# A change to a kernel

A Trainium2 kernel in raw Bass. Each change is traced through the code before it is run; then its result is given, and at the end why.

## The inputs

From the reference program:

~~~python
D_MODEL = 1024
BATCH = 1
SEQ = 256
DEPTH = 2
HEAD_DIM = 64
A_WIDTH = D_MODEL // 2
A_HEADS = A_WIDTH // HEAD_DIM
DILATED_BRANCHES = ((128, 1), (512, 4), (2048, 16))
BLOCK = 128
B_WIDTH = D_MODEL // 2
B_GROUPS = 4
B_GROUP_CH = B_WIDTH // B_GROUPS
CHUNK = 128
C_WIDTH = D_MODEL // 2
CONV_WIDTH = 31
D_WIDTH = D_MODEL // 2
D_HEADS = D_WIDTH // HEAD_DIM
N_BUCKETS = 32
MAX_DISTANCE = 2048
N_GROUPS = 4
EXPERTS_PER_GROUP = 4
N_EXPERTS = N_GROUPS * EXPERTS_PER_GROUP
EXPERT_TOP_K = 2
D_EXPERT = D_MODEL // 2
EPS = 1e-6
NEG = -1e30
N_EVEN = (DEPTH + 1) // 2
N_ODD = DEPTH // 2
DEPTH_2 = 1
GRID_W = 64
D_A = D_MODEL
A_BLOCKS = 16
A_BW = D_A // A_BLOCKS
CONV_W = 4
RG_C = 8.0
N_HEADS = 16
D_B = N_HEADS * HEAD_DIM
WIN_R = 8
WIN_C = 16
IN_SPLITS = (D_A, D_A, D_B, D_B, D_B, D_B, D_MODEL, D_MODEL)
IN_COLS = sum(IN_SPLITS)
_drawn_inputs = setup_inputs
def setup_inputs(seed=0):
    out = dict(first_inputs(seed))
    for name, value in second_inputs(seed + 1).items():
        if name != "x":
            out[name + "_2"] = value
    return out
def setup_inputs(seed=0):
    import zlib
    import numpy as np
    out = dict(_drawn_inputs(seed))
    spreads = {}
    factors = {'ev_gmlp_ln_g': 3.842,
     'ev_gmlp_ln_b': 8.0,
     'ev_b_s': 2.827,
     'od_b_dw': 7.937,
     'od_conv_ln_g': 2.678,
     'od_conv_ln_b': 8.0,
     'moe_b_group': 8.0,
     'moe_b_router': 8.0,
     'g_pre_2': 3.391,
     'b_r_f_2': 50.764,
     'b_i_f_2': 29.635,
     'b_r_b_2': 59.419,
     'b_i_b_2': 29.833,
     'rpb_2': 8.0,
     'g_final_2': 8.53,
     'conv_b_2': 4.234}
    for name, (base, spread) in spreads.items():
        noise = np.random.default_rng([zlib.crc32(name.encode()), seed]).standard_normal(out[name].shape)
        drawn = base * np.exp(spread * noise) if base else spread * noise
        out[name] = __import__('jax').numpy.asarray(drawn.astype(out[name].dtype))
    for name, factor in factors.items():
        out[name] = (out[name] * factor).astype(out[name].dtype)
    return out
~~~

## The kernel

This version passes the check below. Parts that the changes do not touch are left out, as marked.

~~~python
from contextlib import ExitStack
import numpy as np
import concourse.bass as bass
from concourse import mybir
F32 = mybir.dt.float32
BF16 = mybir.dt.bfloat16
I32 = mybir.dt.int32
ALU = mybir.AluOpType
ACT = mybir.ActivationFunctionType
AX = mybir.AxisListType.X
P = 128
D = 1024
KT = D // P
S = 256
# ... lines 15 to 35 left out
K_ID, K_GE, K_LT, K_ONE, K_NEG, K_NAM, K_IOTA, K_W = 0, 128, 256, 384, 512, 640, 704, 832
# ... lines 37 to 92 left out
def program(nc, a, out):
    ctx = ExitStack()
    with ctx:
        named = {}
        def sem(name):
            if name not in named:
                named[name] = ctx.enter_context(nc.semaphore(name))
            return named[name]
# ... lines 101 to 125 left out
        ps = [ctx.enter_context(nc.psum_tensor(f"bank{n}", [P, 512], F32)) for n in range(8)]
# ... lines 127 to 194 left out
        ident = kc[:, K_ID:K_ID + P]
        ge = kc[:, K_GE:K_GE + P]
        lt = kc[:, K_LT:K_LT + P]
        ones = kc[:, K_ONE:K_ONE + P]
# ... lines 199 to 306 left out
        def _(sp):
# ... lines 308 to 351 left out
        def _(pe):
# ... lines 353 to 392 left out
                if t:
                    mm.then_inc(unit_done if b else bank_full[k0], 1)
            def quarter_by_token(name, lhs, q):
                b, part = divmod(q, 2)
                if q == 0:
                    held[name] = weights()
                k0 = bank_of(name, b)
                for k in range(4 * part, 4 * part + 4):
                    mm = pe.matmul(ps[k0][:, :], lhs[:, k, b * P:(b + 1) * P], held[name][:, k, :],
                                   start=(k == 0), stop=(k == KT - 1))
                if part:
                    mm.then_inc(unit_done if b else bank_full[k0], 1)
            def by_token(name, lhs, middle=lambda: None, order=range(KT), arrived=lambda b, k: None):
                w = weights()
                for b in range(TT):
                    if b:
                        middle()
                    k0 = bank_of(name, b)
                    for i, k in enumerate(order):
                        arrived(b, k)
                        mm = pe.matmul(ps[k0][:, :], lhs[:, k, b * P:(b + 1) * P], w[:, k, :],
                                       start=(i == 0), stop=(i == KT - 1))
                    mm.then_inc(unit_done if b else bank_full[k0], 1)
            def group_main(group, parts=range(4)):
                bank, side = group_bank(group), group // 6
                for r in parts:
                    if r == 0 and group in (0, 6):
                        pe.wait_ge(sem("setup_ready"), 4 if group else 1)
                    elif r == 0:
                        pe.wait_ge(sem("ada_ready"), 4 * group)
                    w = weights(2048)
                    for k in (2 * r, 2 * r + 1):
                        for g in range(4):
                            mm = pe.matmul(bank[32 * g:32 * g + 32, :], c_rep[:, side, k, :],
                                           w[:, k % 2, 512 * g:512 * g + 512], start=(k == 0), stop=(k == KT - 1),
                                           tile_position=(0, 32 * g))
                    mm.then_inc(unit_done, 1)
            def group_whole(group, last):
                pe.wait_ge(sem("ada_ready"), 4 * group)
                pe.wait_ge(sem("modulation_summed"), summed_at(unit_of[f"ada{last}"]))
                part = sum_of(last)
                for g in range(4):
                    mm = pe.matmul(group_bank(group)[32 * g:32 * g + 32, :], ones[:, 0:32],
# ... lines 436 to 441 stand in the diff
                for c in range(4):
                    mm = pe.matmul(ps[4][:, 4 * c:4 * c + 4], part[:, c * P:(c + 1) * P], one_of_32,
                                   start=True, stop=True)
                mm.then_inc(sem("ada_cols_full"), 1)
            def last_columns():
                pe.wait_ge(sem("ada_ready"), 28)
                for n in (28, 29):
                    pe.wait_ge(sem("modulation_summed"), summed_at(unit_of[f"ada{n}"]))
                    part = sum_of(n)
                    for c in range(4):
                        o = 4 * (n - 28) + c
                        mm = pe.matmul(ps[4][:, o:o + 1], part[:, c * P:(c + 1) * P], ones[:, 0:1],
                                       start=True, stop=True)
                mm.then_inc(sem("ada_cols_full"), 1)
            def gate_row(name, b):
                if b == 0:
                    pe.wait_ge(sem("diag_ready"), "BD".index(name[-1]) + 1)
                k0 = bank_of(name, b)
                pe.matmul(ps[k0][:, :], ones, gate_diag[:, b * 512:(b + 1) * 512], start=True, stop=True)\
                  .then_inc(bank_full[k0], 1)
            def turn_x():
                pe.wait_ge(sem("xn_ready_act"), 1)
                pe.wait_ge(sem("xn_ready_dve"), 1)
                for b in range(4):
                    for k in (2 * b, 2 * b + 1):
                        for t in range(TT):
                            o = (k % 2) * S + t * P
                            mm = pe.transpose(ps[b][:, o:o + P], xn[:, t, k * P:(k + 1) * P], ident)
                    mm.then_inc(sem("turned"), 1)
            def turn_half(r, t, part):
                for k in range(4 * part, 4 * part + 4):
                    mm = pe.transpose(turned_bank(r, t, part)[:, k % 4 * P:k % 4 * P + P],
                                      xn[:, t, k * P:(k + 1) * P], ident)
                return mm
            def turn_tile(r, t):
                no = r - 1
                pe.wait_ge(sem("xn_dve"), 2 * no + t + 1)
                if t == 1:
                    pe.wait_ge(sem("xn_act"), no + 1)
                for part in range(2):
                    turn_half(r, t, part).then_inc(sem("tile_turned"), 1)
            def state_there(r):
                def arrived(k):
                    if r == 0:
                        engine, n = ("dve" if k % 4 >= 2 else "act"), 2 * (k // 4) + (k % 2 if k else 1)
                    else:
                        engine, n = ("act", k) if k < 4 else ("dve", k - 4)
                    pe.wait_ge(sem(f"hT_{engine}"), 4 * r + n + 1)
                return arrived
            def turn_rows(which, blocks):
                rows_wait(pe, which)
                for n, rows in blocks:
                    mm = pe.transpose(ps[5][:, n * P:n * P + rows], stage[0:rows, n, :], ident[0:rows, 0:rows])
                mm.then_inc(sem("cv_full"), 1)
            pe.wait_ge(sem("kc_loaded"), 16)
            turn_rows("urgent", ((0, P),))
            group_main(0, (0,))
            pe.wait_ge(sem("onehot_loaded"), 32)
            pe.wait_ge(sem("constants_ready"), 1)
            pe.matmul(ps[7][0:8, 0:384], rel_ext[0:64, :], onehot[0:64, :], start=True, stop=True)\
              .then_inc(sem("setup_full"), 1)
# ... lines 503 to 515 stand in the diff
                ks, qs = ([v[64 * half:64 * half + 64, p, :] for half in range(2)] for v in (kT, qT))
                for half in range(2):
                    pe.matmul(ps[6 + half][:, 0:S], qs[half][:, P:S], ks[half], start=True, stop=True)
                for half in range(2):
                    pe.matmul(ps[6 + half][:, S:S + P], qs[half][:, 0:P], ks[half][:, 0:P], start=True, stop=True)\
                      .then_inc(sem("scores_full"), 1)
            def stick_scores(p):
                pe.wait_ge(sem("o_taken"), 8 if p < 3 else 10)
                banks = [stick_bank(2 * p + half) for half in range(2)]
                ks, qs = ([v[64 * half:64 * half + 64, p, :] for half in range(2)] for v in (kT, qT))
                for half in range(2):
                    pe.matmul(banks[half][:, 0:S], ks[half][:, 0:P], qs[half], start=True, stop=True)
                for half in range(2):
                    pe.matmul(banks[half][:, S:S + P], ks[half][:, P:S], qs[half][:, P:S], start=False, stop=True,
                              skip_group_check=True).then_inc(sem("scores_full"), 1)
            def stick_sums(p):
                for h in (2 * p, 2 * p + 1):
                    pe.wait_ge(sem("probs_ready"), 8 + h + 1)
                    sp_h, bank = sp_sb[:, h % 4, :], stick_bank(h)
                    pe.matmul(bank[:, 0:S], neg_ge, sp_h[:, 0:S], start=False, stop=True, skip_group_check=True)
                    pe.matmul(bank[:, S:S + P], neg_ge, sp_h[:, S:S + P], start=False, stop=True,
                              skip_group_check=True)
                    pe.matmul(bank[:, P:S], neg_ones, sp_h[:, S:S + P], start=False, stop=True,
                              skip_group_check=True).then_inc(sem("probsT_full"), 1)
            def stick_values(p):
                pe.wait_ge(sem("probsT_ready"), 8 + 2 * p + 2)
                bank = stick_bank(2 * p)
                outs = [bank[64 * half:64 * half + 64, 0:S] for half in range(2)]
                vs = [v_tok[:, :, 64 * (2 * p + half):64 * (2 * p + half) + 64] for half in range(2)]
                for half in range(2):
                    pe.matmul(outs[half], vs[half][:, 0, :], att_sb[:, half, 0:S], start=True, stop=True)
                for half in range(2):
                    mm = pe.matmul(outs[half][:, P:S], vs[half][:, 1, :], att_sb[:, half, S:S + P], start=False, stop=True,
                                   skip_group_check=True)
                mm.then_inc(sem("o_full"), 2)
            def pair_scores(p):
                if p:
                    pe.wait_ge(sem("max_ready"), 8 + 2 * p)
                for t in range(TT):
                    for half in range(2):
                        q, k = (v[64 * half:64 * half + 64, p % 4, :] for v in (qT, kT))
                        mm = pe.matmul(ps[6 + half][:, t * S:(t + 1) * S], q[:, t * P:(t + 1) * P], k,
                                       start=True, stop=True)
                        if t:
                            mm.then_inc(sem("scores_full"), 1)
            def turn_near(h):
# ... lines 562 to 567 left out
                for m, blk in enumerate((p[:, 0:P], p[:, S:S + P], p[:, P:S], p[:, S + P:2 * S])):
                    mm = pe.transpose(ps[5][:, m * P:(m + 1) * P], blk, ident)
                mm.then_inc(sem("probsT_full"), 1)
            def pair_values(p):
# ... lines 572 to 575 left out
                        c = 64 * (2 * p % 8 + half)
                        mm = pe.matmul(ps[4][64 * half:64 * half + 64, 0:S], v_tok[:, t, c:c + 64],
                                       near_prT[half][:, t * S:(t + 1) * S], start=(t == 0), stop=(t == TT - 1),
                                       skip_group_check=True)
                mm.then_inc(sem("o_full"), 2)
            def turn(h):
                pe.wait_ge(sem("probs_ready"), h + 1)
                if h % 2:
                    pe.wait_ge(sem("probsT_ready"), h)
                elif h:
                    pe.wait_ge(sem("o_taken"), h)
                p = pr[:, h % 2, :]
                for m, blk in enumerate((p[:, S:S + P], p[:, 0:P], p[:, P:S])):
                    mm = pe.transpose(ps[5][:, m * P:(m + 1) * P], blk, ident)
                mm.then_inc(sem("probsT_full"), 1)
            def values(p):
                pe.wait_ge(sem("probsT_ready"), 2 * p + 2)
                outs = [ps[5][64 * half:64 * half + 64, 0:S] for half in range(2)]
                vs = [v_tok[:, :, 64 * (2 * p + half):64 * (2 * p + half) + 64] for half in range(2)]
                for half in range(2):
                    pe.matmul(outs[half], vs[half][:, 0, :], dilated_prT[half][:, 0:S], start=True, stop=True)
                for half in range(2):
                    mm = pe.matmul(outs[half][:, P:S], vs[half][:, 1, :], dilated_prT[half][:, S:S + P], start=False,
                                   stop=True, skip_group_check=True)
                mm.then_inc(sem("o_full"), 2)
            def experts(layer):
                first = moe_start[layer]
                gate = ("gateB", "gateD")[layer]
                pe.wait_ge(sem("rw_loaded"), 16 * 7 * (layer + 1))
                group = ROUTED_GROUPS[layer]
                pe.wait_ge(sem("ada_ready"), 4 * group)
                for r in range(2):
                    for g in range(4):
                        state_there(2 * layer + 1)(4 * r + g)
                        mm = pe.matmul(ps[4][32 * g:32 * g + 32, 0:S], rw[:, 4 * r + g, :], hT[:, 4 * r + g, :],
                                       start=(r == 0), stop=(r == 1), tile_position=(0, 32 * g))
                mm.then_inc(sem("routing_sums_full"), 1)
                gate_row(gate, 0)
                pe.wait_ge(sem("constants_ready"), 2 * layer + 2)
                pe.wait_ge(sem("routed"), 4 * layer + 1)
                for t in range(TT):
                    mm = pe.matmul(ps[4][:, S + 20 * t:S + 20 * t + 20], logit_parts[:, t * P:(t + 1) * P], sel,
                                   start=True, stop=True)
                mm.then_inc(sem("routing_sums_full"), 1)
# ... lines 620 to 625 stand in the diff
                pe.matmul(ps[4][:, 400:416], ones, mask[:, 0, :], start=True, stop=False)
                pe.matmul(ps[4][:, 400:416], lt, mask[:, 1, :], start=False, stop=True)
                pe.matmul(ps[4][:, 416:432], ones, mask[:, 0, :], start=True, stop=False)
                pe.matmul(ps[4][:, 416:432], ones, mask[:, 1, :], start=False, stop=True)\
                  .then_inc(sem("routing_sums_full"), 1)
                group_main(group, (3,))
                def left_over():
                    pe.wait_ge(sem("ada_part_taken"), copied_at(group))
                    pe.wait_ge(sem("routed"), 4 * layer + 4)
                    pe.matmul(ps[5][:, 480:512], ones, rt[:, 576:608], start=True, stop=True)\
                      .then_inc(sem("over_full"), 1)
                def clear_sums():
                    taken(pe, gate)
                    pe.wait_ge(sem("constants_ready"), 2 * layer + 3)
                    zero = hidT[:, 0:2, :].rearrange("p a b -> p (a b)").bitcast(BF16)
                    for b in range(4):
                        mm = pe.matmul(ps[b][:, :], zero[:, 0:P], zero, start=True, stop=True, skip_group_check=True)
                def landed(m, j):
                    n = first + m
                    pe.wait_ge(loaded[n % RING], (j + (n // RING + 1)) * 16)
                done = PAIRS * layer
                def gather(j):
                    pe.wait_ge(sem("pick_ready"), j + (done + 1))
                    for b in range(2):
                        for k in range(4 * b, 4 * b + 4):
                            for t in range(TT):
                                mm = pe.matmul(ps[6 + b][:, (k % 4) * P:(k % 4 + 1) * P],
                                               xn[:, t, k * P:(k + 1) * P], pick[:, t, :],
                                               start=(t == 0), stop=(t == TT - 1))
                        mm.then_inc(sem("gather_full"), 1)
                def by_split(what, which, emit, order, ahead=None, first_uneven=None):
                    name = {n: f"{what}_{n}_of_{layer}" for n in ("rare", 1, 3, 2, "done")}
                    def usual():
                        with nc.body(name[2], valid_engines=[pe.engine]):
                            emit(2)
                            leaves = pe.br(name["done"])
                            if ahead is not None:
                                leaves.branch_hint(ahead)
                    def uneven(n):
                        with nc.body(name[n], valid_engines=[pe.engine]):
                            if n == 1 and first_uneven is not None:
                                here = first_uneven
                            else:
                                here = pe.mark_branch_hint_location()
# ... lines 670 to 683 left out
                def chunks(bank, lhs, k, m0, cut, n, start, stop):
                    s0 = (first + m0) % RING
                    for g in range(CHUNKS):
                        col, e = CHUNK * g, int(g >= n)
                        mm = pe.matmul(bank[col:col + CHUNK, :], lhs[:, k, col:col + CHUNK], ring[:, (s0 + e) % RING, cut],
                                       start=start, stop=stop, tile_position=(0, col))
                    return mm
                def gate_up(j, n):
                    pe.wait_ge(sem("x_cur_act"), j + (done + 1))
                    for bank, m0 in ((4, 0), (5, 2)):
                        landed(m0, j)
                        landed(m0 + 1, j)
                        for k in range(KT):
                            if bank == 4 and k == 4:
                                pe.wait_ge(sem("x_cur_dve"), j + (done + 1))
                            mm = chunks(ps[bank], x_cur, k, m0, slice(k * 512, k * 512 + 512), n,
# ... lines 700 to 714 left out
                def turn_hid(j):
                    pe.wait_ge(sem("hid_ready"), j + (done + 1))
                    for f in range(4):
                        mm = pe.transpose(ps[4][:, f * P:(f + 1) * P], hid.rearrange("p (a f) -> p f a", f=4)[:, f, :],
                                          ident)
                    mm.then_inc(sem("hidT_full"), 1)
                def turn_weights(j):
                    pe.wait_ge(sem("pick_g_ready"), j + (done + 1))
                    for t in range(TT):
                        mm = pe.transpose(ps[5][:, t * P:(t + 1) * P], pick_g[:, t, :], ident)
                    mm.then_inc(sem("gT_full"), 1)
                    pe.wait_ge(sem("late_ready"), layer + 1)
                    pe.reg_load(split_reg, split[0:1, layer, bass.ds(j + 1, 1)])
                    landed(4, j)
                    landed(5, j)
                    with pe.If(j < PAIRS - 1):
                        pe.wait_ge(sem("x_cur_act"), j + (done + 2))
                        pe.wait_ge(sem("x_cur_dve"), j + (done + 2))
                def down(j, n):
                    pe.wait_ge(sem("hidT_ready"), j + (done + 1))
                    for half in range(2):
                        for f in range(4):
                            mm = chunks(ps[6 + half], hidT, f, 4,
                                        slice(f * D + half * 512, f * D + half * 512 + 512), n,
                                        f == 0, f == 3)
                        if half == 0:
                            mm.then_inc(sem("down_full"), 1)
                        else:
                            mm.then_inc(unit_done, 2)
                clear_sums()
                pe.wait_ge(sem("pick_ready"), done + 1)
                pe.reg_load(split_reg, split[0:1, layer, 0:1])
                gather(0)
                left_over()
                with pe.Fori(0, PAIRS) as j:
                    which = pe.snap(split_reg)
                    pe.reg_alu(uneven_reg, split_reg, 1, ALU.bitwise_and)
                    ahead = pe.mark_branch_hint_location(uneven_reg)
                    later = []
                    by_split("gate_up", which, lambda n: gate_up(j, n), "usual first", ahead)
                    with pe.If(j > 0):
                        results(j - 1)
                    with pe.If(j < PAIRS - 1):
                        gather(j + 1)
                    turn_hid(j)
                    with pe.If(j > 0):
                        scatter(j - 1)
                    turn_weights(j)
                    by_split("down", which, lambda n: down(j, n), "usual first")
                    pe.wait_ge(sem("g_cur_ready"), j + (done + 1))
                group_columns(group)
                results(PAIRS - 1)
                scatter(PAIRS - 1)
                unit[0] = first + 6 * PAIRS
# ... lines 769 to 774 stand in the diff
                with nc.body(f"late_pe{layer}", valid_engines=[pe.engine]):
                    left_over_tokens(layer)
                nc.switch_bb(f"on_pe{layer}")
            def left_over_tokens(layer):
                r = 2 * layer + 2
                pe.wait_ge(sem("x_half"), 4 * r)
                pe.wait_ge(sem("ada_ready"), 4 * ROUTED_GROUPS[layer] + 4)
                late_experts(layer)
                pe.wait_ge(sem(f"late_xn{layer}"), 1)
                for t in range(TT):
                    for part in range(2):
                        mm = turn_half(r, t, part)
                mm.then_inc(sem(f"late_turned{layer}"), 1)
                pe.br(f"on_pe{layer}")
            def late_experts(layer):
                with pe.Fori(0, LATE) as j:
                    there = pe.value_load(late[0:1, layer, 0, bass.ds(j, 1)], min_val=0, max_val=1)
                    with pe.If(there > 0):
                        for m, w in enumerate(o_w[:2]):
                            pe.wait_ge(sem(f"o_loaded{layer}{m}"), j * 16 + 16)
                            wv = w.rearrange("p (k c) -> p k c", c=512)
                            for c in range(4):
                                for k in range(KT):
                                    mm = pe.matmul(ps[2 * m + c // 2][:, (c % 2) * S:(c % 2) * S + S],
                                                   wv[:, k, c * P:(c + 1) * P], hT[:, k, :],
                                                   start=(k == 0), stop=(k == KT - 1))
                        mm.then_inc(sem(f"o_hid_full{layer}"), 1)
                        pe.wait_ge(sem(f"o_hid_ready{layer}"), j + 1)
                        pe.wait_ge(sem(f"o_loaded{layer}2"), j * 16 + 16)
                        wv = o_w[2].rearrange("p (f c) -> p f c", c=D)
                        for t in range(TT):
                            for half in range(2):
                                for f in range(4):
                                    mm = pe.matmul(ps[4 + 2 * t + half][:, :], o_hidT[:, f, t * P:(t + 1) * P],
                                                   wv[:, f, half * 512:(half + 1) * 512],
                                                   start=(f == 0), stop=(f == 3))
                        mm.then_inc(sem(f"o_y_full{layer}"), 1)
                        pe.wait_ge(sem(f"o_y_taken{layer}"), j + 1)
            by_channel("ev0", hT, arrived=state_there(0))
            pe.wait_ge(sem("cv_ready"), 2)
            turn_rows("taps", ((2, 124), (3, 32)))
            by_channel("ev1", hT)
            def first_dilated():
                for name in ("ev0", "ev1"):
# ... lines 819 to 870 left out
            def mixed_products(r, near_there, far_sem, far_count, group):
# ... lines 872 to 875 left out
                def product(bank, tokens, w, start, done):
                    for k in range(4):
                        mm = pe.matmul(ps[bank][:, :], tokens[:, k, :], w[:, k, :], start=(start and k == 0), stop=(k == 3),
# ... lines 879 to 909 left out
            def late_products():
                near, far = slice(4, 8), slice(0, 4)
                def product(bank, tokens, w, start, done, by=1):
                    for k in range(4):
                        mm = pe.matmul(bank[:, :], tokens[:, k, :], w[:, k, :], start=(start and k == 0), stop=(k == 3),
# ... lines 915 to 949 left out
            def first_scores():
# ... lines 951 to 956 left out
                for ct in range(4):
                    mm = pe.matmul(ps[4][:, S:2 * S], ones, cacc[:, ct, :], start=(ct == 0), stop=(ct == 3))
# ... lines 959 to 968 left out
            for ct in range(4):
                mm = pe.matmul(ps[2][:, S:2 * S], ones, csq[:, ct, :], start=(ct == 0), stop=(ct == 3))
# ... lines 971 to 1048 left out
            def output_products():
                first_cols, last_cols = weights(), weights()
                def product(bank, tokens, w, start=True):
                    for k in range(4):
                        mm = pe.matmul(bank[:, :], tokens[:, k, :], w[:, k, :], start=(start and k == 0), stop=(k == 3),
# ... lines 1054 to 1074 left out
        def _(act):
# ... lines 1076 to 1083 left out
            act.preload_act_table(ACT.Silu)
            def cond(n, c0):
                return act.activation(c_rep[:, n, :, :], bc(cv[:, c0:c0 + KT].unsqueeze(2), [P, KT, 32]), ACT.Silu)
            act.wait_ge(sem("cv_full"), 1)
            act.copy(cv[:, 0:P], ps[5][:, 0:P]).then_inc(sem("cv_ready"), 1)
            act.wait_ge(sem("cv_ready"), 1)
# ... lines 1090 to 1193 left out
            def softplus_log(h):
                b = h % 4
                act.wait_ge(sem("abs_ready"), h + 1)
                step(act.activation(e_sb[:, b, :], e_sb[:, b, :], ACT.Exp))
                step.wait()
                act.activation(e_sb[:, b, :], e_sb[:, b, :], ACT.Ln, bias=1.0).then_inc(sem("log_ready"), 1)
# ... lines 1200 to 1203 left out
            def stick_out(p):
                act.wait_ge(sem("o_full"), 8 + 2 * p + 2)
                act.copy(oT[:, 4 + p, :], stick_bank(2 * p)[:, 0:S]).then_inc(sem("o_taken"), 2)
# ... lines 1207 to 1213 left out
            def pair_out(p):
                act.wait_ge(sem("o_full"), 16 + 2 * p + 2)
                act.copy(oT[:, p, :], ps[4][:, 0:S]).then_inc(sem("o_taken"), 2)
            def dilated_out(p):
                act.wait_ge(sem("o_full"), 2 * p + 2)
                act.copy(oT[:, p, :], ps[5][:, 0:S]).then_inc(sem("o_taken"), 2)
            def early_diagonals(name):
# ... lines 1221 to 1223 left out
                for k in range(KT):
                    ins = act.activation(gate_diag[:, k * P:(k + 1) * P], ident, ACT.Copy,
# ... lines 1226 to 1230 left out
            def experts(layer):
# ... lines 1232 to 1249 left out
                def pair(j, last=False):
                    act.wait_ge(unit_done, j * 6 + done_at(first + 1))
                    act.activation(silu_g, ps[4][:, :], ACT.Silu).then_inc(sem("silu_ready"), 1)
# ... lines 1253 to 1265 left out
            def late_experts(layer):
                with act.Fori(0, LATE) as j:
                    there = act.value_load(late[0:1, layer, 0, bass.ds(j, 1)], min_val=0, max_val=1)
                    with act.If(there > 0):
                        act.wait_ge(sem(f"o_hid_full{layer}"), j + 1)
                        for b in range(2):
                            ins = act.activation(o_silu[:, 2 * b:2 * b + 2, :],
                                                 ps[b][:, :].rearrange("p (a b) -> p a b", b=S), ACT.Silu)
                        ins.then_inc(sem(f"o_silu_ready{layer}"), 1)
            def left_over_tokens(layer):
                act.preload_act_table(ACT.Silu)
                late_experts(layer)
                act.preload_act_table(ACT.Sqrt)
# ... lines 1279 to 1288 left out
            act.wait_ge(sem("cv_full"), 2)
            act.copy(cv[:, P:CV_DW], ps[5][:, P:CV_DW]).then_inc(sem("cv_ready"), 1)
# ... lines 1291 to 1293 left out
            act.wait_ge(sem("cv_ready"), 2)
# ... lines 1295 to 1298 left out
            act.wait_ge(sem("cv_full"), 3)
            act.copy(cv[:, CV_DW:CV_DW + 124], ps[5][:, 2 * P:2 * P + 124])
            act.copy(cv[:, CV_CW2:CV_END], ps[5][:, 3 * P:3 * P + 32]).then_inc(sem("cv_ready"), 1)
# ... lines 1302 to 1321 left out
                    group_copy(1)
                    root(small[:, MV + 4:MV + 6], "ms_ready", "root_ready", 2)
                if p == 2:
                    both("ev3", uT, ACT.Gelu_apprx_tanh)
            def routed_norm(r):
                no = r - 1
                act.preload_act_table(ACT.Sqrt)
                halves = ((0, 1), (0, 0), (1, 0)) if r == 1 else ((1, 0), (0, 0), (0, 1))
                for n, (t, h) in enumerate(halves):
                    act.wait_ge(sem("x_half"), 4 * no + n + 1)
                    square_half(t, h, mix_squares)
                    if (t, h) == (0, r // 2):
                        act.wait_ge(sem("x_sum"), 4 * no + n + 1)
                        tile_root(0, no, sq(0, h))
                act.wait_ge(sem("x_half"), 4 * no + 4)
                square_half(1, 1, mix_squares)
                act.wait_ge(sem("x_sum"), 4 * no + 4)
                tile_root(1, no, sq(1, 1))
                second_tile(r)
                for t in range(TT):
                    tile_out(r, t)
                act.preload_act_table(ACT.Exp)
            act.wait_ge(sem("gmlp_ready"), 2)
            early_diagonals("gateB")
            routed_norm(1)
            experts(0)
            act.preload_act_table(ACT.Sqrt)
            some = late_flag(0)
            state_norm(2)
            go_on(0, some)
            for t in range(TT):
                tile_out(2, t)
            both("od0", aT)
            both("od1", glT, ACT.Tanh, 0.5)
            act.preload_act_table_set("natural_log_exp_and_others")
            both("od2", qT, scale=0.125)
            group_copy(4)
            both("od3", kT)
            group_copy(5)
            for h in range(3):
                softplus_log(h)
            take("od4", 0, v_tok[:, 0, :])
            softplus_log(3)
            take("od4", 1, v_tok[:, 1, :])
# ... lines 1366 to 1385 stand in the diff
                                     bias=cv[:, CV_LNB + ct:CV_LNB + ct + 1], scale=cv[:, CV_LNG + ct:CV_LNG + ct + 1])
            ins.then_inc(sem("conv_ready"), 1)
            early_diagonals("gateD")
            routed_norm(3)
            act.dma_start(fn_bc, a["final_norm_g"].partition_broadcast(P)).then_inc(sem("last_gains_loaded"), 16)
            experts(1)
            act.preload_act_table(ACT.Sqrt)
            some = late_flag(1)
            state_norm(4)
            go_on(1, some)
            for t in range(TT):
                tile_out(4, t)
            root(small[:, RSTD:RSTD + 2], "ms_ready", "root_ready", 4)
            for i, name in enumerate(("in0", "in1")):
                for b in range(2):
                    c = 4 * i + 2 * b
                    take(name, b, xa_raw[:, c:c + 2, 2:2 + S])
            both("in4", qT, scale=0.125)
            both("in6", kT)
            tokens("in8", v_tok)
            def half_tanh(name, dst, signal=None):
                for b in range(2):
                    if signal is None:
                        take(name, b, dst[:, 2 * b:2 * b + 2, :], ACT.Tanh, 0.5)
                        continue
                    src, _ = full_at(act, name, b)
                    act.activation(dst[:, 2 * b:2 * b + 2, :], src[:, :].rearrange("p (a b) -> p a b", b=S),
                                   ACT.Tanh, scale=0.5).then_inc(sem(signal), 1)
            def recurrence(ct, way):
                n = 2 * ct + way
                act.wait_ge(sem("rg_gates_full"), 2 * ct + 2)
                if ct:
                    act.wait_ge(sem("rg_scanned"), n - 1)
                t, t_i = rg_t[way], rg_ti[way]
                hr, hi = 16 + 16 * way + ct, 24 + 16 * way + ct
                step(act.activation(t, ps[4][:, way * S:way * S + S], ACT.Tanh, scale=0.5, bias=rgc[:, hr:hr + 1]))
                act.activation(t_i, ps[5][:, way * S:way * S + S], ACT.Tanh, scale=0.5, bias=rgc[:, hi:hi + 1])\
                   .then_inc(sem("rg_gates_taken"), 1)
                step.wait()
                c = 8 * way + ct
                step(act.activation(rg_decay[way], t, ACT.Exp, scale=rgt[:, c:c + 1], bias=rgt[:, c:c + 1]))
                step(act.activation(t, t, ACT.Tanh, scale=rgc[:, c:c + 1], bias=rgc[:, c:c + 1]))
            def recurrence_roots():
                step.wait()
                for way in range(2):
                    act.activation(rg_root[way], rg_t[way], ACT.Sqrt).then_inc(sem("rg_root_ready"), 1)
            def evict(name):
# ... lines 1433 to 1446 left out
                if name == "in9":
                    act.wait_ge(sem("o_full"), 16 + 8)
# ... lines 1449 to 1485 left out
            act.preload_act_table(ACT.Sqrt)
# ... lines 1487 to 1502 left out
        def _(dve):
# ... lines 1504 to 1717 left out
            def score_max(kind, ahead=0):
# ... lines 1719 to 1723 left out
                bank, p = ps[6 + n % 2], pr[:, n % 2, :]
# ... lines 1725 to 1736 left out
                for m, (cut, n_row, bias) in enumerate(both):
                    step(ttr(by_row(p[:, cut], n_row), by_row(bank[:, cut], n_row), bias, ALU.add, ALU.max, -3e38,
# ... lines 1739 to 1788 left out
            def late_list(layer):
# ... lines 1790 to 1792 left out
                step(dve.tensor_tensor_scan(place, ones[:, 0:EXPERTS], has, 0.0, ALU.mult, ALU.add))
# ... lines 1794 to 2026 left out
            dve.wait_ge(sem("cv_ready"), 2)
# ... lines 2028 to 2134 left out
            def times_gate_row(tmp, bank, half, read, count):
                dve.tensor_tensor(tmp, bank[:, :], gate_bc[:, half * 512:half * 512 + 512], ALU.mult).then_inc(read, 1)
# ... lines 2137 to 2144 left out
            def routing_constants():
                step(dve.tensor_tensor(sel, ident[:, 0:20], ident[:, 32:52], ALU.add))
                for g in (2, 3):
                    step.wait()
                    ins = dve.tensor_tensor(sel, sel, ident[:, 32 * g:32 * g + 20], ALU.add)
# ... lines 2150 to 2192 left out
            def routed_norm(r, beside_products):
# ... lines 2194 to 2201 left out
                bank = ps[2 * (n % 2)]
                step(dve.tensor_tensor(t0, bank[:, :], gate_bc[:, 512:1024], ALU.mult))
                times_gate_row(t1, bank, 0, sem("product_added"), 2 + 1)
# ... lines 2205 to 2253 left out
            dve.wait_ge(sem("cv_ready"), 3)
# ... lines 2255 to 2452 left out
            def add_product(t, h, bank, done=False):
                dve.wait_ge(sem("product_added"), n_added[0])
                v = half_of(x, t, h)
                ins = dve.tensor_tensor(v, v, bank[:, :], ALU.add)
# ... lines 2457 to 2535 left out
        def _(pool):
            step = Steps(pool, "pool_steps")
            sent = Steps(pool, "pool_sent", 16)
            def load_router(layer):
                with nc.allow_non_contiguous_dma(reason="rows of four logits"):
                    srcs = [a["moe_w_group"][layer]] + [a["moe_w_router"][layer, g] for g in range(4)]
                    for n, src in enumerate(srcs):
                        pool.dma_start(rw[:, :, 4 * n:4 * n + 4], src.rearrange("(p k) g -> p k g", p=P))\
                           .then_inc(sem("rw_loaded"), 16)
                pool.dma_start(rb[:, 0:4], a["moe_b_group"][layer].partition_broadcast(P))\
                   .then_inc(sem("rw_loaded"), 16)
                pool.dma_start(rb[:, 4:20], a["moe_b_router"][layer].rearrange("g e -> (g e)").partition_broadcast(P))\
                   .then_inc(sem("rw_loaded"), 16)
# ... lines 2549 to 2562 left out
            load_router(0)
# ... lines 2564 to 2591 left out
                    which = late[0:1, layer, 1, bass.ds(j, 1)] if not isinstance(j, int) else late[0:1, layer, 1, 0:1]
                    expert = pool.value_load(which, min_val=0, max_val=EXPERTS - 1)
                    for m, w in enumerate((a["moe_w_gate"], a["moe_w_up"], a["moe_w_down"])):
                        order = "e (k p) c -> p (e k) c" if m == 2 else "e (p k) c -> p (e k) c"
                        src = w[layer][bass.ds(expert, 1)].rearrange(order, p=P)
                        pool.dma_start(o_w[m].rearrange("p (k c) -> p k c", c=src.shape[2]), src)\
                            .then_inc(sem(f"o_loaded{layer}{m}"), 16)
                there = pool.value_load(late[0:1, layer, 0, 0:1], min_val=0, max_val=1)
                with pool.If(there > 0):
                    load(0)
                with pool.Fori(1, LATE) as j:
                    there = pool.value_load(late[0:1, layer, 0, bass.ds(j, 1)], min_val=0, max_val=1)
                    with pool.If(there > 0):
                        pool.wait_ge(sem(f"o_y_taken{layer}"), j)
                        load(j)
            def load_bias(pair):
                with nc.allow_non_contiguous_dma(reason="one row per query"):
                    for half, h in ((0, 0), (0, 1), (1, 0), (1, 1)):
                        src = bass.AP(rpb_dram.tensor, (2 * pair + h) * 7 * P + (1 - half) * P + 1,
                                      [[1, GRID], [P, 6], [1, GRID]])
                        dst = bias_n[64 * half:64 * half + 64, pair % 2, h, :].rearrange("p (i c) -> p i c", c=GRID)
                        pool.dma_start(dst, src).then_inc(sem(f"bias_n_loaded{pair % 2}"), 16)
            def load_gates(ct):
                for s_, name in enumerate(("w_r_f_2", "w_i_f_2", "w_r_b_2", "w_i_b_2")):
                    for half in range(2):
                        p0 = 64 * (half if s_ % 2 == 0 else 1 - half)
                        pool.dma_start(rg_w[p0:p0 + 64, ct % 2, s_, :], a[name][0, 2 * ct + half])\
                            .then_inc(sem(f"rg_w_loaded{ct % 2}"), 16)
            def turn_channels(ct):
                for p0 in (0, 64):
                    pool.dma_start(xc_turned[p0:p0 + 64, ct % 2, :], xc[64 - p0:P - p0, ct, :])\
                        .then_inc(sem(f"xc_turned_loaded{ct % 2}"), 16)
            pool.wait_ge(sem("ada_ready"), 8)
            broadcast_gate(0, mod[:, 16:24])
            affine_by_row(0)
            pool.wait_ge(sem("ada_ready"), 12)
            step(pool.memset(rpb_pad[0:16, :, :], 0.0))
            step.wait()
            with nc.allow_non_contiguous_dma(reason="short rows"):
                sent(pool.dma_start(rpb_pad[0:16, :, 48:79], a["rpb_2"][0, :, 4:11, :]))
            sent.wait()
            turned_row = bass.AP(rpb_pad.tensor, rpb_pad.offset + P - 1, [[rpb_pad.ap[0][0], 16], [P, 7], [-1, P]])
            step(pool.tensor_copy(rpb_back[0:16, :, :], turned_row))
            step.wait()
# ... lines 2636 to 2643 stand in the diff
                load_bias(n)
                load_gates(n)
            affine_by_row(1)
            overflow(1)
            pool.wait_ge(sem("xc_ready"), 1)
            for n in range(2):
                turn_channels(n)
            pool.wait_ge(sem("half_gate_ready"), 1)
            broadcast_gate(2, half_gate[:, :])
            for h in range(12):
                if h % 2 == 0:
                    pool.wait_ge(sem("max_ready"), 8 + h + 2)
                    load_bias(h // 2 + 2)
                if h < KT - 2:
                    pool.wait_ge(sem("rg_gates_full"), 2 * h + 2)
                    load_gates(h + 2)
                    turn_channels(h + 2)
_INS = ["x", "c", "rel_bias", "norm1_g", "norm2_g", "w_ada", "b_ada", "ev_w_in", "ev_w_out", "ev_gmlp_ln_g",
        "ev_gmlp_ln_b", "ev_w_s", "ev_b_s", "od_w_in", "od_w_out", "od_w_dw", "od_b_dw", "od_conv_ln_g",
        "od_conv_ln_b", "moe_w_group", "moe_b_group", "moe_w_router", "moe_b_router", "moe_w_gate", "moe_w_up",
        "moe_w_down", "final_norm_g", "c_2", "g_pre_2", "w_c_2", "b_c_2", "w_in_2", "conv_w_2", "conv_b_2",
        "w_r_f_2", "b_r_f_2", "w_i_f_2", "b_i_f_2", "lam_f_2", "w_r_b_2", "b_r_b_2", "w_i_b_2", "b_i_b_2",
        "lam_b_2", "rpb_2", "w_pa_2", "w_pb_2", "w_o_2", "g_final_2"]
def kernel(**inputs):
    import concourse.bacc as bacc
    from concourse.bass_utils import run_bass_kernel_spmd
    nc = bacc.Bacc("TRN2", target_bir_lowering=False, num_devices=1)
    main, early, onehot = tables()
    arrays = {name: np.ascontiguousarray(inputs[name]) for name in _INS}
    arrays |= {"k_main": main, "k_early": early, "k_onehot": onehot}
    sent, aps = {}, {}
    for name, v in arrays.items():
        sent[f"in_{name}"] = v
        aps[name] = nc.dram_tensor(f"in_{name}", v.shape, mybir.dt.from_np(v.dtype), kind="ExternalInput").ap()
    out = nc.dram_tensor("out_0", (1, S, D), F32, kind="ExternalOutput").ap()
    program(nc, aps, out)
    r = run_bass_kernel_spmd(nc, [sent], core_ids=[0])
    return r.results[0]["out_0"]
~~~

## The check

Each version is built for the chip and then run in the instruction-level simulator with its race detector on. The run must end, and the outputs must be finite and agree with the reference within bounds. A version can fail by a data race, a semaphore race, a deadlock, NaN or inf, wrong values, a read of memory that it has not written, or a refusal by the build. The simulator fills memory that was never written with NaN and refuses most reads of bytes that still belong to an earlier tile. The race detector takes semaphore waits and drains, with what follows from them, as order. Queue order serves between TensorE's matmuls and transposes, except in the row-tile case below; on another engine it does not order a compute instruction's write after an earlier compute instruction's read, whatever the distance. It also counts as data races, when nothing orders them, two engines on one PSUM bank and 32-partition quadrant, reads included; two matmuls from different row tiles of one tiling mode into one bank and quadrant; and two Pool instructions in which different Q7 cores both read or both write the same 16 partitions, the cores being counted from each operand's start partition. A wait on an engine's compute instruction covers its earlier compute instructions. Most reads of SBUF or PSUM bytes last written under another tensor's name are refused, padding included.

## Change 1, to the kernel above

~~~diff
--- before.py
+++ after.py
@@ -436,6 +436,9 @@
                                    part[:, 512 * g:512 * g + 512], start=True, stop=True, tile_position=(0, 32 * g))
                 mm.then_inc(sem("group_whole"), 1)
             one_of_32 = ident.rearrange("p (g r) -> p r g", r=32)[:, 0, :]
+            def keep_going(times, bank=4):
+                for _ in range(times):
+                    pe.matmul(ps[bank][:, 384:512], ones, ident, start=True, stop=True)
             def group_columns(group):
                 part = group_part(group)
                 pe.wait_ge(sem("ada_part_taken"), copied_at(group))
@@ -503,13 +506,16 @@
             group_main(0, (1,))
             turn_rows("norms", ((1, 116),))
             group_main(0, (2,))
+            keep_going(6, 5)
             pe.wait_ge(sem("ws_loaded"), 16)
             for g in range(4):
                 mm = pe.transpose(ps[6][:, g * P:(g + 1) * P], ws_raw[:, g, :], ident)
             mm.then_inc(sem("setup_full"), 1)
             turn_x()
             group_main(0, (3,))
+            keep_going(2, 5)
             group_columns(0)
+            keep_going(6, 5)
             def scores(p):
                 if p:
                     pe.wait_ge(sem("max_ready"), 2 * p)
@@ -620,6 +626,7 @@
                 gate_row(gate, 1)
                 group_main(group, (2,))
                 pe.addr_align(256, 1, 0)
+                keep_going(6)
                 pe.wait_ge(sem("routed"), 4 * layer + 3)
                 mask = rt[:, 512:512 + 32].rearrange("p (t e) -> p t e", e=EXPERTS)
                 pe.matmul(ps[4][:, 384:400], lt, mask[:, 0, :], start=True, stop=True)
@@ -769,6 +776,7 @@
             def state_turned(layer):
                 r = 2 * layer + 2
                 pe.addr_align(256, 0, 0)
+                keep_going((5, 13)[layer])
                 for t in range(TT):
                     turn_tile(r, t)
                 pe.br_cond(pe.snap(split_reg) > 0, f"late_pe{layer}", f"on_pe{layer}")
@@ -1366,20 +1374,25 @@
             act.wait_ge(sem("conv_steps"), 2)
             act.activation(csq[:, :, :], cacc[:, :, :], ACT.Square).then_inc(sem("conv_ready"), 1)
             for p in range(4):
+                if p == 3:
+                    act.wait_ge(sem("o_full"), 8 + 2 * 2 + 2)
                 for h in (2 * p, 2 * p + 1):
                     stick_exp(h)
                 if p < 2:
                     softplus_log(2 * p + 4)
-                stick_out(p)
+                if p == 1:
+                    softplus_log(7)
                 if p == 3:
-                    act.preload_act_table(ACT.Silu)
-                if p < 2:
-                    softplus_log(2 * p + 5)
-                if p == 2:
+                    stick_out(2)
                     act.wait_ge(sem("ms_ready"), 3)
                     step(act.activation(crs, crs, ACT.Ln))
                     step.wait()
                     act.activation(crs, crs, ACT.Exp, scale=-0.5).then_inc(sem("root_ready"), 1)
+                if p != 2:
+                    stick_out(p)
+                if p == 0:
+                    softplus_log(5)
+            act.preload_act_table(ACT.Silu)
             act.wait_ge(sem("conv_steps"), 3)
             for ct in range(4):
                 ins = act.activation(oT[:, ct, :], cacc[:, ct, :], ACT.Silu,
@@ -2636,8 +2649,8 @@
             pool.dma_start(rpb_dram, rpb_back[0:16, :, :]).then_inc(sem("rpb_sent"), 16)
             pool.wait_ge(sem("rpb_sent"), 16)
             pool.wait_ge(sem("rb_used"), 1)
+            load_router(1)
             overflow(0)
-            load_router(1)
             pool.wait_ge(sem("ada_ready"), 20)
             broadcast_gate(1, mod[:, 64:72])
             for n in range(2):
~~~

### Trace

1. The hunks, in order.
- H1 adds `keep_going(times, bank=4)`: `times` matmuls into `ps[bank][:, 384:512]` from `ones` and `ident`, with no wait and no increment.
- H2 adds `keep_going(6, 5)` after `group_main(0, (2,))`, `keep_going(2, 5)` after `group_main(0, (3,))`, and `keep_going(6, 5)` after `group_columns(0)`; all write bank 5.
- H3 adds `keep_going(6)` on bank 4 in `experts`, before `pe.wait_ge(sem("routed"), 4 * layer + 3)`.
- H4 adds `keep_going((5, 13)[layer])` on bank 4 at the head of `state_turned`.
- H5 reorders the ScalarE stick loop: `softplus_log`, `stick_out`, the `crs` root, the Silu preload, and a new `o_full` wait; it touches `e_sb`, `oT`, the stick banks, `abs_ready`, `log_ready`, `o_taken`, `root_ready`.
- H6 swaps `load_router(1)` and `overflow(0)` on Pool: `rw`, `rb`, `rw_loaded`.

2. H1 operands. Both inputs are [128, 128] views of `kc` in SBUF. The output is 128 fp32 columns inside one bank. `pe.wait_ge(sem("kc_loaded"), 16)` precedes the first call, so the bytes are written under the name `kc`. The instruction is legal.

3. H2, first call: who else touches bank 5? The TensorE order is `turn_rows("urgent", ((0, P),))`, later `turn_rows("norms", ((1, 116),))`, `group_main(0, (2,))`, `keep_going(6, 5)`.
- `turn_rows` writes `ps[5][:, n * P:n * P + rows]` and increments `cv_full`: 1 for "urgent", 2 for "norms" (columns 128 to 243).
- ScalarE reads them with `act.wait_ge(sem("cv_full"), 2)` then `act.copy(cv[:, P:CV_DW], ps[5][:, P:CV_DW]).then_inc(sem("cv_ready"), 1)`, which brings `cv_ready` to 2.
- The new matmuls write columns 384 to 511 of the same bank on all 128 partitions, so all four quadrants. The Trainium skill, "PSUM — Partial Sum Buffer", states that two engines on one bank and quadrant collide even at disjoint columns, and the check counts this as a data race.

4. Does a TensorE wait between "norms" and the first call cover that copy? Only `group_main(0, (2,))` lies between. With `r = 2` neither `r == 0` branch runs, so there is no `setup_ready` or `ada_ready` wait. The remaining call is `weights(2048)`, whose body is left out. The only printed TensorE wait on that counter, `pe.wait_ge(sem("cv_ready"), 2)`, stands after `by_channel("ev0", hT, ...)`, long after all three calls. It exists so that `turn_rows("taps", ...)` may write bank 5 again. So the passing code has an explicit wait before it reuses bank 5 after this copy.

5. Where does the copy stand in ScalarE's order? It is at line 1289, after the code that starts at line 1087 and after the function definitions. TensorE's earlier waits (`kc_loaded`, `setup_ready` 1 in `group_main(0, (0,))`, `onehot_loaded` and `constants_ready` 1 among them) come before `cv_full` reaches 2, so none can follow from the copy. The copy is released by the "norms" transpose, and the six writes follow that transpose by eight matmuls. Nothing printed orders either side after the other. In the opposite direction, ScalarE waits only on `cv_full` 2, which is earlier than the new matmuls. The pair is unordered on the printed lines, whichever executes first.

6. H2, second and third calls. `turn_x()` waits on `xn_ready_act` 1, and `group_columns(0)` waits on `ada_part_taken`. If ScalarE makes those increments after line 1289, the wait covers the copy and these two calls are ordered. Those ScalarE lines are left out. `group_bank` is also left out, so whether group 0 accumulates in bank 5, where `start=True` would clear its written-bits between parts 2 and 3, cannot be read here. The finding of step 5 is independent of both.

7. H3: is bank 4 free of readers? The logits land in `ps[4][:, S + 20 * t:S + 20 * t + 20]`, columns 256 to 295, and `routing_sums_full` releases a reader.
- Layer 0 waits `routed` 1 before that matmul and `routed` 3 before writing columns 384 to 431. The new writes come before the wait for 3.
- The last printed `routed` wait ahead of them is 1 (5 in layer 1), which precedes the logits and cannot cover their reader.
- A wait for `routed` 2 is not printed; the first line of that block and `bank_of` are not shown.
- `gate_row(gate, 1)` goes through `bank_of`, which may wait on another engine.
This is a second possible bank conflict, later in the run. The bits are harmless: each later group at columns 384, 400 and 416 opens with `start=True`.

8. H4. Before `state_turned(layer)`, `group_columns(group)` writes `ps[4][:, 0:16]` and increments `ada_cols_full`; `results(PAIRS - 1)` and `scatter(PAIRS - 1)` follow. Their bodies and the reader of those columns are left out, so the order of the 5 and 13 new writes against that read cannot be settled. Any fault here is met after step 5.

9. H5 by hand. New ScalarE order:
- p=0: exp 0, 1; log 4; out 0; log 5.
- p=1: exp 2, 3; log 6; log 7; out 1.
- p=2: exp 4, 5.
- p=3: wait `o_full` 14; exp 6, 7; out 2; root; out 3.
The logs still run 4, 5, 6, 7, so `log_ready` counts in the same order. `o_taken` goes 10, 12, 14, 16 from 8, as before, only later. `stick_scores(3)` waits `o_taken` 10, given by out 0, which has not moved.

10. Does delaying out 2 break a buffer or close a cycle? `att_sb[:, half, ...]` has one slot per half, read by `stick_values(2)`. The old `stick_out(2)` waited `o_full >= 8 + 2 * 2 + 2 = 14` before exp 6; the new explicit wait is the same 14, so the overwrite stays ordered. `stick_values(2)` needs `probsT_ready` 14, from exp 5, which precedes that wait. No printed TensorE stick function waits on `o_taken` 14. Log 7 uses slot `7 % 4 = 3` and needs `abs_ready` 8, which follows scores 3 and thus out 0. The Silu preload is now after the last Exp and Ln. No cycle shows in the printed lines.

11. H6. `load_router(1)` still follows `pool.wait_ge(sem("rb_used"), 1)`. It loses whatever `overflow(0)` waited for before it. `rw` was read by the layer 0 routing matmuls; `rb` is the router bias, so `rb_used` plausibly follows the logits and thus those matmuls, but the incrementing line is left out. The count is unchanged: seven DMAs per layer, waits at 112 and 224. TensorE passed 112 before the logits, so the same chain separates the two batches. No fault is shown.

12. Weighing. The first new access in program order is `keep_going(6, 5)` after `group_main(0, (2,))`. It writes all quadrants of bank 5 while ScalarE's `act.copy(cv[:, P:CV_DW], ps[5][:, P:CV_DW])` is outstanding, and the wait that would order them, `cv_ready` 2, comes later on TensorE. This lack of order holds on every schedule unless the unseen `weights` supplies it. The bank 4 writes of steps 7 and 8 are further candidates of the same kind. H5 and H6 show no fault. The forecast is a data race reported as a PSUM bank conflict on bank 5 during setup.

Verdict before the run: it fails with a data race (chance of passing: 30 in 100).

### Result

The version failed with a data race.

~~~text
PsumBankConflict: PSUM bank conflict (core 0): PE WRITE(bank5) and the earlier Activation READ(bank5) both use PSUM bank 5, partitions 0-31, and nothing orders them: the earlier instruction is Activation instruction #14 and engine PE is only synchronized with Activation instructions through #10.
Prior Instruction I-3615 : ACT TensorCopy wait:S[cv_full]>=2 out=[dt.float32@cv_set+128:[[400, 128], [1, 116]]] in=[dt.float32@bank5_set+128:[[512, 128], [1, 116]]]  update:S[cv_ready]++1
Current Instruction I-334 :  PE Matmult out=[dt.float32@bank5_set+384:[[512, 128], [1, 128]]] in=[dt.float32@kc_set:[[836, 128], [1, 128]], dt.float32@kc_set+384:[[836, 128], [1, 128]]] start_tensor_calc=True stop_tensor_calc=True tile_size=(128, 128) tile_position=(0, 0) 
~~~

## Trying a fix

Step 5 found it: Activation #14 reads bank 5 columns 128 to 243, while PE I-334 writes 384 to 511, synchronized only through #10. The first call needs `cv_ready` 2. Steps 7 and 8 likely show the same slip on bank 4, so later waits guard those calls.

~~~diff
--- before.py
+++ after.py
@@ -507,4 +507,5 @@
             turn_rows("norms", ((1, 116),))
             group_main(0, (2,))
+            pe.wait_ge(sem("cv_ready"), 2)
             keep_going(6, 5)
             pe.wait_ge(sem("ws_loaded"), 16)
@@ -627,6 +628,6 @@
                 group_main(group, (2,))
                 pe.addr_align(256, 1, 0)
+                pe.wait_ge(sem("routed"), 4 * layer + 3)
                 keep_going(6)
-                pe.wait_ge(sem("routed"), 4 * layer + 3)
                 mask = rt[:, 512:512 + 32].rearrange("p (t e) -> p t e", e=EXPERTS)
                 pe.matmul(ps[4][:, 384:400], lt, mask[:, 0, :], start=True, stop=True)
@@ -777,4 +778,5 @@
                 r = 2 * layer + 2
                 pe.addr_align(256, 0, 0)
+                pe.wait_ge(sem("ada_ready"), 4 * ROUTED_GROUPS[layer] + 4)
                 keep_going((5, 13)[layer])
                 for t in range(TT):
~~~

`cv_ready` 2 orders all three bank 5 calls after the copy, which had already run when the failing matmul came, so no cycle is likely. `routed` 3 already guards bank 4 writes. The `ada_ready` count is the one the late path waits for; a deadlock there is possible if its increments need the turned tiles. Left-out users of bank 5 and the ScalarE reordering remain risks. Chance of passing: 77 in 100.

The patched version passed the check.

The pass confirms that `cv_ready` 2 orders the bank 5 calls after the copy and that the feared `ada_ready` deadlock did not occur; the patched version was not run on a chip. This cures the reported fault. The two bank 4 edits rest on a guess at left-out readers, were not tested alone and may add needless order. The fillers in `experts` no longer overlap the `routed` wait, and those in `state_turned` start only after `ada_ready`.

## Why change 1 failed

The deciding rule is in the check and in the Trainium skill, "PSUM — Partial Sum Buffer": two engines on one bank and quadrant need an order even at disjoint columns. Before the change, `pe.wait_ge(sem("cv_ready"), 2)` stood ahead of the next printed write to bank 5, `turn_rows("taps", ...)`.

A chip would be harmed where the two overlap in time: by that page the run ends with status 1004 and the colliding read mostly returns wrong data, here into `cv`.

The trace in hindsight. The forecast was right. Steps 3 to 5 decided it, naming the copy, bank 5 and the late `cv_ready` wait. Two details are false, and neither bears on the forecast. Step 5 puts the copy at line 1289, but that line is its `cv_full` wait and the copy is line 1290. Step 7 says that the first line of its block is not shown, but the diff prints all of lines 620 to 625, starting with `gate_row(gate, 1)`.

Steps 4 and 12 rested on the left-out `weights`; the message settles that doubt. Step 6 rested on left-out ScalarE lines and `group_bank`: the patched version keeps all three calls on bank 5 and passes, so no fault of group 0 shows there, while whether `turn_x()` or `group_columns(0)` alone would order the later calls is not run. Steps 7 and 8 rested on `bank_of`, `results` and `scatter`. Both places were guarded in the patched version, so whether the unguarded bank 4 calls race stays open. Steps 10 and 11 leaned on unseen lines, step 11 on a guess about `rb_used`; the patched version keeps both reorderings, which clears them in the simulator only.

To carry over. When filler matmuls are added into spare columns of a PSUM bank, list every ScalarE or VectorE access to that bank that earlier increments have released. Check that a TensorE wait covering each one stands before the first filler, because disjoint columns give no protection within a bank and quadrant.
